# A change to a kernel

A Trainium2 kernel in raw Bass for eight cores. Each change is traced through the code before it is run; then its result is given, and at the end why.

## The inputs

From the reference program:

~~~python
D_MODEL = 1024
BATCH = 16
SEQ = 4096
DEPTH = 1
GRID_W = 64
CTX_LEN = 256
POOL_WIDTH = 512
POOL_WINDOWS = (2, 4, 8, 16)
POOL_GROUPS = len(POOL_WINDOWS)
POOL_GC = POOL_WIDTH // POOL_GROUPS
N_HEADS = 16
N_KV_HEADS = 4
GROUP = N_HEADS // N_KV_HEADS
HEAD_DIM = 64
ATTN_WIDTH = N_HEADS * HEAD_DIM
KV_WIDTH = N_KV_HEADS * HEAD_DIM
WINDOW = 128
Q_BLOCK = 128
ROPE_BASE = 10000.0
ROPE_AXIS_DIM = HEAD_DIM // 2
EPS = 1e-6
NEG_INF = -1e30
SPLITS = (POOL_WIDTH, POOL_WIDTH, ATTN_WIDTH, KV_WIDTH, KV_WIDTH, ATTN_WIDTH, 2 * D_MODEL)
IN_WIDTH = POOL_WIDTH * 2 + ATTN_WIDTH * 2 + KV_WIDTH * 2 + 2 * D_MODEL
K_OFF = 2 * POOL_WIDTH + ATTN_WIDTH
V_OFF = K_OFF + KV_WIDTH
kernel_name = "hybrid_pool_window_gqa_dit_block"
def setup_inputs(seed: int = 0) -> dict:
    key = jax.random.key(seed)
    ks = jax.random.split(key, 16)
    f32 = jnp.float32
    nrm = lambda k, shp, s: jax.random.normal(k, shp, f32) * s
    return {
        "x": nrm(ks[0], (BATCH, SEQ, D_MODEL), 1.0),
        "c": nrm(ks[1], (BATCH, D_MODEL), 1.0),
        "ctx": nrm(ks[2], (BATCH, CTX_LEN, D_MODEL), 1.0),
        "c_ctx": nrm(ks[3], (D_MODEL,), 1.0),
        "w_mod": nrm(ks[4], (DEPTH, D_MODEL, 3 * D_MODEL), 0.5 * D_MODEL ** -0.5),
        "b_mod": nrm(ks[5], (DEPTH, 3 * D_MODEL), 0.02),
        "norm_pre_g": 1.0 + nrm(ks[6], (DEPTH, D_MODEL), 0.05),
        "norm_post_g": 1.0 + nrm(ks[7], (DEPTH, D_MODEL), 0.05),
        "w_in": nrm(ks[8], (DEPTH, D_MODEL, IN_WIDTH), D_MODEL ** -0.5),
        "pool_w": nrm(ks[9], (DEPTH, POOL_GROUPS, POOL_GC, POOL_GC), POOL_GC ** -0.5),
        "pool_scale": 0.5 + nrm(ks[10], (DEPTH, POOL_WIDTH), 0.1),
        "sink": nrm(ks[11], (DEPTH, N_HEADS), 0.5),
        "w_branch_a": nrm(ks[12], (DEPTH, POOL_WIDTH, D_MODEL), POOL_WIDTH ** -0.5),
        "w_branch_b": nrm(ks[13], (DEPTH, ATTN_WIDTH, D_MODEL), ATTN_WIDTH ** -0.5),
        "w_out": nrm(ks[14], (DEPTH, D_MODEL, D_MODEL), D_MODEL ** -0.5),
    }
~~~

## The kernel

This version passes the check below. Parts that the changes do not touch are left out, as marked.

~~~python
import numpy as np
from contextlib import ExitStack
import concourse.bass as bass
import concourse.mybir as mybir
from concourse.ap import AP
from concourse.bass_utils import run_bass_kernel_spmd
F32 = mybir.dt.float32
BF16 = mybir.dt.bfloat16
AF = mybir.ActivationFunctionType
ALU = mybir.AluOpType
D = 1024
NCORES = 8
BPC = 2
CTX = 256
EPS = 1e-6
HP = [0, 4, 1, 5, 2, 6, 3, 7, 8, 12, 9, 13, 10, 14, 11, 15]
POOL_WINDOWS = (2, 4, 8, 16)
ENGINES = ("pe", "act", "dve", "pool", "sp")
class Buf:
    __slots__ = ("name", "last_w", "readers", "excl", "touch")
    def __init__(self, name, excl=False):
        self.name = name
        self.last_w = None
        self.readers = []
        self.touch = 0
        self.excl = excl
class Tracker:
    def __init__(self):
        self.ops = {e: [] for e in ENGINES}
        self.count = {}
        self.known = {e: {} for e in ENGINES}
        self.snap = {}
        self.opn = 0
    def _need(self, eng, ev, waits):
        if ev is None:
            return
        key, val = ev
        if eng == "pe" and key == "pe":
            return
        if self.known[eng].get(key, 0) >= val:
            return
        if val > self.count.get(key, 0):
            raise RuntimeError(f"pending event {ev} needed by {eng}")
        waits[key] = max(waits.get(key, 0), val)
    def _apply_waits(self, eng, waits):
        kn = self.known[eng]
        for key, val in waits.items():
            if kn.get(key, 0) < val:
                kn[key] = val
            sn = self.snap.get((key, val))
            if sn:
                for k2, v2 in sn.items():
                    if kn.get(k2, 0) < v2:
                        kn[k2] = v2
    def emit(self, eng, fn, reads=(), writes=(), inc=True, dma_sem=None):
        waits = {}
        self.opn += 1
# ... lines 58 to 86 left out
        for b in writes:
            b.last_w = ev
            b.readers = []
        self.ops[eng].append((sorted(waits.items()), fn, incspec))
        return ev
    def barrier(self):
        allv = dict(self.count)
        for eng in ENGINES:
            waits = {}
            for key, val in allv.items():
                if val > 0 and self.known[eng].get(key, 0) < val:
                    if eng == "pe" and key == "pe":
                        continue
                    waits[key] = val
            self._apply_waits(eng, waits)
            if waits:
                self.ops[eng].append((sorted(waits.items()), None, None))
    def final_wait(self, eng, keys):
        waits = {k: self.count[k] for k in keys if self.count.get(k, 0) > 0}
        self._apply_waits(eng, waits)
        self.ops[eng].append((sorted(waits.items()), None, None))
    def replay_engine(self, eng, eobj, sems):
        for waits, fn, incspec in self.ops[eng]:
            for key, val in waits:
                eobj.wait_ge(sems[key], val)
            if fn is None:
                continue
            ins = fn(eobj)
            if incspec is not None:
                ins.then_inc(sems[incspec[0]], incspec[1])
# ... lines 117 to 146 left out
def build_program(L, STOP=0):
    NT = L // 128
    nc = bass.Bass("TRN2", target_bir_lowering=False)
    def din(name, shape):
        return nc.dram_tensor(name, list(shape), F32, kind="ExternalInput").ap()
# ... lines 152 to 169 left out
    y_d = nc.dram_tensor("y", [BPC, L, D], F32, kind="ExternalOutput").ap()
    ggs_d = nc.dram_tensor("gg_scr", [BPC, D], F32, kind="ExternalOutput").ap()
    tr = Tracker()
    E = tr.emit
    es = ExitStack()
    semkeys = list(ENGINES)
    def pstep(t):
        return t[:].ap[0][0]
    def view(t, off, dims):
        a = t[:]
        return AP(a.tensor, a.offset + off, [[a.ap[0][0], 128]] + [list(d) for d in dims])
    def pview(t, p0, pn, off, dims):
        a = t[p0:p0 + pn]
        return AP(a.tensor, a.offset + off, [[a.ap[0][0], pn]] + [list(d) for d in dims])
    with es:
        def sb(name, shape, dt, stack=es):
            return stack.enter_context(nc.sbuf_tensor("s_" + name, list(shape), dt))
        Wtok = sb("Wtok", [128, 8, 3072], BF16)
        Wfeat = sb("Wfeat", [128, 8, 2560], BF16)
        Wa = sb("Wa", [128, 4, D], BF16)
        Wb = sb("Wb", [128, 8, D], BF16)
        Wo = sb("Wo", [128, 8, D], BF16)
        Wp = sb("Wp", [128, 4, 128], BF16)
        ident = sb("ident", [128, 128], BF16)
        band = sb("band", [128, 640], BF16)
        mh = sb("mh", [128, 1], F32)
        gs = sb("gs", [128, 32], F32)
        sh = sb("sh", [128, 32], F32)
        gg = sb("gg", [128, D], F32)
        esink = sb("esink", [128, 16], F32)
        kTc = sb("kTc", [128, 2, CTX], BF16)
        vc = sb("vc", [128, 2, 4, 66], BF16)
        NPB = 7
        pball = es.enter_context(nc.psum_tensor("pball", [128, NPB * 512], F32))
        tbank = es.enter_context(nc.psum_tensor("tbank", [128, 1024], BF16))
        pbuf = [Buf(f"pb{i}", excl=True) for i in range(NPB)]
        tbuf = Buf("tbank", excl=True)
        busy = set()
        def claim(js):
            tr.opn += 1
            for j in js:
                pbuf[j].touch = tr.opn
        def next_bank():
            j = min((q for q in range(NPB) if q not in busy), key=lambda q: pbuf[q].touch)
            claim([j])
            return pball[:, j * 512:(j + 1) * 512], pbuf[j]
        def next_pair():
            j = min((q for q in range(NPB - 1) if not busy & {q, q + 1}), key=lambda q: max(pbuf[q].touch, pbuf[q + 1].touch))
            claim([j, j + 1])
            return j, [pbuf[j], pbuf[j + 1]]
        def hold_pair():
            j, bufs = next_pair()
            busy.update((j, j + 1))
            return j, bufs
        def release(j):
            busy.difference_update((j, j + 1))
        def pbv(j, off, dims):
            return view(pball, j * 512 + off, dims)
        B = {}
        def bf(name):
            if name not in B:
                B[name] = Buf(name)
            return B[name]
        dma_sems = []
        def dsem(name):
            if name not in dma_sems:
                dma_sems.append(name)
            return name
        E("pool", lambda e: e.memset(mh[:], -0.5), writes=[bf("mh")])
        def ld(dst_ap, src_ap, bname):
            s_ = dsem("d_" + bname)
            E("sp", lambda e: e.dma_start(out=dst_ap, in_=src_ap), writes=[bf(bname)], dma_sem=s_)
        with ExitStack() as ps_:
            identf = sb("identf", [128, 128], F32, ps_)
            NS = 5
            stg = [sb(f"stg{i}", [128, 1536], F32, ps_) for i in range(NS)]
            pscl = sb("pscl", [128, 512], F32, ps_)
            sinkb = sb("sinkb", [128, 16], F32, ps_)
            E("pool", lambda e: e.memset(identf[:], 0.0), writes=[bf("identf")])
            E("pool", lambda e: e.affine_select(out=identf[:], in_=identf[:], pattern=[[-1, 128]],
                                                compare_op=ALU.not_equal, fill=1.0, base=0, channel_multiplier=1),
              reads=[bf("identf")], writes=[bf("identf")])
            E("pool", lambda e: e.tensor_copy(out=ident[:], in_=identf[:]), reads=[bf("identf")], writes=[bf("ident")])
            ld(pscl[:], pscale_d.partition_broadcast(128), "pscl")
            ld(sinkb[:], sink_d.partition_broadcast(128), "sinkb")
            cast_rr = {"i": 0, "s": 0}
            def load_cast(dst_ap, src_ap, n, dst_buf, mul_ap=None):
                si = cast_rr["s"] % NS
                cast_rr["s"] += 1
                sbuf_ = bf(f"stg{si}")
                s_ = dsem(f"d_stg{si}")
                E("sp", lambda e: e.dma_start(out=stg[si][:, 0:n], in_=src_ap), writes=[sbuf_], dma_sem=s_)
                if mul_ap is not None:
                    E("dve", lambda e: e.tensor_tensor(out=dst_ap, in0=stg[si][:, 0:n], in1=mul_ap, op=ALU.mult),
                      reads=[sbuf_, bf("pscl")], writes=[dst_buf])
# ... lines 265 to 302 left out
            def load_wmod(blk):
                wi = blk % 2
                E("sp", lambda e: e.dma_start(
                    out=wst[wi][:], in_=wmod_d[:, blk * 512:(blk + 1) * 512].rearrange("(k p) n -> p k n", p=128)),
                  writes=[bf(f"wst{wi}")], dma_sem=dsem(f"d_wst{wi}"))
# ... lines 308 to 362 left out
        NX = 3
        NR = 3
        NPT = 6
        xs_ = [sb(f"xt{i}", [128, D], F32) for i in range(NX)]
        ropet = [sb(f"ropet{i}", [128, 128], F32) for i in range(NX)]
        xsb = sb("xsb", [128, D], BF16)
        hT = [sb(f"hT{i}", [128, 8, 128], BF16) for i in range(3)]
        qrot = sb("qrot", [128, D], BF16)
        yb = sb("yb", [128, D], BF16)
        krot = sb("krot", [128, 256], BF16)
        rt1 = sb("rt1", [128, 512], F32)
        rt2 = sb("rt2", [128, 512], F32)
        qT = sb("qT", [128, 8, 128], BF16)
        kT = [sb(f"kT{i}", [128, 2, 128], BF16) for i in range(NR)]
        Vr = [sb(f"Vr{i}", [128, 4, 66], BF16) for i in range(NR)]
        xa = [sb(f"xa{i}", [128, 512], BF16) for i in range(NR)]
        ttmp = sb("ttmp", [128, 512], BF16)
        Gb = sb("Gb", [128, D], BF16)
        Gbr = sb("Gbr", [128, 512], F32)
        Ga = sb("Ga", [128, 512], BF16)
        Tm = sb("Tm", [128, 2, 512], BF16)
        PT = [sb(f"PT{i}", [128, 2, 512], BF16) for i in range(NPT)]
        pooled = sb("pooled", [128, 512], BF16)
        ybT = sb("ybT", [128, 8, 128], BF16)
        mgT = sb("mgT", [128, 8, 128], BF16)
        mu = [sb(f"mu{i}", [128, 512], F32) for i in range(2)]
        mv = sb("mv", [128, 512], F32)
        small = sb("small", [128, 64], F32)
        for i in range(NR):
            E("pool", lambda e, i=i: e.memset(Vr[i][:, :, 64:66], 1.0), writes=[bf(f"Vr{i}")])
        E("pool", lambda e: e.memset(vc[:, :, :, 64:66], 1.0), writes=[bf("vc")])
        c_eps1 = float(D * EPS)
        c_eps2 = float(D * 16.0 * EPS)
# ... lines 396 to 401 left out
        NW = len(work)
        def issue_load(k):
            if k >= NW:
                return
            kind, b, i = work[k]
            slot = k % NX
            src = ctx_d if kind == "ctx" else x_d
            E("sp", lambda e: e.dma_start(out=xs_[slot][:], in_=src[b, i * 128:(i + 1) * 128, :]),
              writes=[bf(f"xt{slot}")], dma_sem=dsem(f"d_x{slot}"))
            if kind == "lat":
                E("sp", lambda e: e.dma_start(out=ropet[slot][:], in_=rope_d[i]), writes=[bf(f"ropet{slot}")],
                  dma_sem=dsem(f"d_rope{slot}"))
        def norm_stat(k):
            if k >= NW:
                return
            xt = xs_[k % NX]
            xb = bf(f"xt{k % NX}")
            E("act", lambda e: e.activation(out=xsb[:], in_=xt[:], func=AF.Square, accum_out=small[:, 0:1]),
              reads=[xb], writes=[bf("xsb"), bf("ss")])
            E("dve", lambda e: e.tensor_scalar_add(out=small[:, 1:2], in0=small[:, 0:1], scalar1=c_eps1), reads=[bf("ss")], writes=[bf("ssb")])
            E("pool", lambda e: e.tensor_tensor(out=small[:, 2:3], in0=small[:, 1:2], in1=mh[:], op=ALU.pow),
              reads=[bf("ssb"), bf("mh")], writes=[bf("rstd")])
        def norm_scale(k):
            if k >= NW:
                return
            xt = xs_[k % NX]
            E("act", lambda e: e.activation(out=xsb[:], in_=xt[:], func=AF.Copy, scale=small[:, 2:3]),
              reads=[bf(f"xt{k % NX}"), bf("rstd")], writes=[bf("xsb")])
        def norm_T(k):
            if k >= NW:
                return
            h3 = k % 3
            j = 2 if work[k][0] == "ctx" else work[k][1]
            for c in range(8):
                E("pe", lambda e, c=c: e.transpose(out=tbank[:, c * 128:(c + 1) * 128], in_=xsb[:, c * 128:(c + 1) * 128], identity=ident[:]),
                  reads=[bf("xsb"), bf("ident")], writes=[tbuf], inc=(c == 7))
            for c in range(8):
                E("dve", lambda e, c=c: e.tensor_scalar(out=hT[h3][:, c, :], in0=tbank[:, c * 128:(c + 1) * 128],
                                                        scalar1=gs[:, c * 4 + j:c * 4 + j + 1], scalar2=sh[:, c * 4 + j:c * 4 + j + 1],
                                                        op0=ALU.mult, op1=ALU.add),
                  reads=[tbuf, bf("gs"), bf("sh")], writes=[bf(f"hT{h3}_{c}")])
        def proj_tok(k, nb):
            pb, pbb = next_bank()
            h3 = k % 3
            for c in range(8):
                E("pe", lambda e, c=c: e.matmul(out=pb, lhsT=hT[h3][:, c, :], rhs=Wtok[:, c, nb * 512:(nb + 1) * 512],
                                                start=(c == 0), stop=(c == 7)),
                  reads=[bf(f"hT{h3}_{c}"), bf("Wtok")], writes=[pbb], inc=(c == 7))
            return pb, pbb
        def rope(pb, pbb, nheads, rslot, out_t, out_off, out_buf):
            n = nheads * 64
            rb = bf(f"ropet{rslot}")
            cc = view(ropet[rslot], 0, [[0, nheads], [1, 64]])
            po = pb.offset
            E("dve", lambda e: e.tensor_tensor(out=view(rt1, 0, [[64, nheads], [1, 64]]), in0=AP(pb.tensor, po, [pb.ap[0], [64, nheads], [1, 64]]), in1=cc, op=ALU.mult),
              reads=[pbb, rb], writes=[bf("rt1")])
            for a in range(2):
                E("dve", lambda e, a=a: e.tensor_tensor(out=view(rt2, 32 * a, [[64, nheads], [16, 2], [1, 16]]),
                                                        in0=AP(pb.tensor, po + 32 * a + 16, [pb.ap[0], [64, nheads], [-16, 2], [1, 16]]),
                                                        in1=view(ropet[rslot], 64 + 32 * a, [[0, nheads], [16, 2], [1, 16]]), op=ALU.mult),
                  reads=[pbb, rb], writes=[bf(f"rt2_{a}")])
            E("pool", lambda e: e.tensor_tensor(out=out_t[:, out_off:out_off + n], in0=rt1[:, 0:n], in1=rt2[:, 0:n], op=ALU.add),
              reads=[bf("rt1"), bf("rt2_0"), bf("rt2_1")], writes=[out_buf])
        def v_copy(pb, pbb, dst, dbuf):
            E("act", lambda e: e.activation(out=dst, in_=AP(pb.tensor, pb.offset + 256, [pb.ap[0], [64, 4], [1, 64]]), func=AF.Copy),
              reads=[pbb], writes=[dbuf])
        def do_kv(k):
            ring = k % NR
            pb, pbb = proj_tok(k, 2)
            rope(pb, pbb, 4, k % NX, krot, 0, bf("krot"))
            v_copy(pb, pbb, Vr[ring][:, :, 0:64], bf(f"Vr{ring}"))
        def do_kT(k):
            ring = k % NR
            for c in range(2):
                E("pe", lambda e, c=c: e.transpose(out=tbank[:, c * 128:(c + 1) * 128], in_=krot[:, c * 128:(c + 1) * 128], identity=ident[:]),
                  reads=[bf("krot"), bf("ident")], writes=[tbuf], inc=(c == 1))
            E("dve", lambda e: e.tensor_copy(out=view(kT[ring], 0, [[1, 256]]), in_=tbank[:, 0:256]), reads=[tbuf], writes=[bf(f"kT{ring}")])
        def do_xa(k):
            ring = k % NR
            pb, pbb = proj_tok(k, 3)
            E("act", lambda e: e.activation(out=xa[ring][:], in_=pb, func=AF.Copy), reads=[pbb], writes=[bf(f"xa{ring}")])
        def do_q(k, nb):
            pb, pbb = proj_tok(k, nb)
            rope(pb, pbb, 8, k % NX, qrot, nb * 512, bf(f"qrot{nb}"))
        def do_qT(k):
            for c in range(8):
                E("pe", lambda e, c=c: e.transpose(out=tbank[:, c * 128:(c + 1) * 128], in_=qrot[:, c * 128:(c + 1) * 128], identity=ident[:]),
                  reads=[bf(f"qrot{c // 4}"), bf("ident")], writes=[tbuf], inc=(c == 7))
            E("dve", lambda e: e.tensor_copy(out=view(qT, 0, [[1, 1024]]), in_=tbank[:, :]), reads=[tbuf], writes=[bf("qT")])
        def stage_ctx(k):
            t = work[k][2]
            pb, pbb = proj_tok(k, 2)
            E("act", lambda e: e.activation(out=krot[:], in_=AP(pb.tensor, pb.offset, [pb.ap[0], [1, 256]]), func=AF.Copy), reads=[pbb], writes=[bf("krot")])
            v_copy(pb, pbb, vc[:, t, :, 0:64], bf("vc"))
            for c in range(2):
                E("pe", lambda e, c=c: e.transpose(out=tbank[:, c * 128:(c + 1) * 128], in_=krot[:, c * 128:(c + 1) * 128], identity=ident[:]),
                  reads=[bf("krot"), bf("ident")], writes=[tbuf], inc=(c == 1))
            E("dve", lambda e: e.tensor_copy(out=kTc[:, :, t * 128:(t + 1) * 128], in_=view(tbank, 0, [[128, 2], [1, 128]])),
              reads=[tbuf], writes=[bf("kTc")])
        pt_next = [0]
        late_out = []
        def attend(k):
            _, b, i = work[k]
            ring, rprev, rnext = k % NR, (k - 1) % NR, (k + 1) % NR
            slot = k % NX
            h3 = k % 3
            nk = k + 1 if i < NT - 1 else None
            blocks = {"self": (kT[ring], bf(f"kT{ring}"), 0, 128, Vr[ring], bf(f"Vr{ring}"), 0, None)}
            if i > 0:
                blocks["prev"] = (kT[rprev], bf(f"kT{rprev}"), 0, 128, Vr[rprev], bf(f"Vr{rprev}"), 0, 1)
            if i < NT - 1:
                blocks["next"] = (kT[rnext], bf(f"kT{rnext}"), 0, 128, Vr[rnext], bf(f"Vr{rnext}"), 0, -1)
            for t in range(2):
                blocks[f"c{t}"] = (kTc, bf("kTc"), t * 128, CTX, vc, bf("vc"), t * 264, None)
            held = {0: {}, 1: {}}
            def qk(p, name):
                if name not in blocks:
                    return
                kt, kb, koff, kpitch, _, _, _, tri = blocks[name]
                j, bufs = next_pair()
                for par in range(2):
                    rhs_q = pview(qT, 64 * par, 64, p * 512, [[128, 4], [1, 128]])
                    lk = pview(kt, 64 * par, 64, p * kpitch + koff, [[1, 128]])
                    E("pe", lambda e, par=par, rhs_q=rhs_q, lk=lk: e.matmul(out=pbv(j, par * 512, [[1, 512]]), lhsT=lk, rhs=rhs_q, start=True, stop=True),
                      reads=[kb, bf("qT")], writes=[bufs[par]])
                s = pt_next[0] % NPT
                pt_next[0] += 1
                held[p][name] = s
                E("act", lambda e: e.activation(out=view(PT[s], 0, [[1, 1024]]), in_=pbv(j, 0, [[1, 1024]]), func=AF.Exp, scale=0.125),
                  reads=bufs, writes=[bf(f"PT{s}")])
                if tri is not None:
                    E("pool", lambda e: e.affine_select(out=view(PT[s], 0, [[128, 8], [1, 128]]), in_=view(PT[s], 0, [[128, 8], [1, 128]]),
                                                        pattern=[[0, 8], [-tri, 128]], compare_op=ALU.is_ge, fill=0.0, base=0,
                                                        channel_multiplier=tri),
                      reads=[bf(f"PT{s}")], writes=[bf(f"PT{s}")])
            def pv(p):
                j, bufs = hold_pair()
                names = list(held[p])
                for par in range(2):
                    for r in range(4):
                        for ti, name in enumerate(names):
                            _, _, _, _, vt, vb, voff, _ = blocks[name]
                            s = held[p][name]
                            last = ti == len(names) - 1
                            E("pe", lambda e, par=par, r=r, ti=ti, s=s, vt=vt, voff=voff, last=last: e.matmul(
                                out=pbv(j, par * 512 + r * 128, [[1, 65]]), lhsT=PT[s][:, par, r * 128:(r + 1) * 128],
                                rhs=view(vt, voff + (2 * p + par) * 66, [[1, 65]]), start=(ti == 0), stop=last),
                              reads=[bf(f"PT{s}"), vb], writes=[bufs[par]], inc=(r == 3 and last))
                d0 = 8 + 16 * p
                den = view(small, d0, [[4, 2], [1, 4]])
                E("dve", lambda e: e.tensor_tensor(out=den, in0=pbv(j, 64, [[512, 2], [128, 4]]),
                                                   in1=view(esink, 8 * p, [[1, 2], [2, 4]]), op=ALU.add),
                  reads=bufs + [bf("esink")], writes=[bf(f"den{p}")])
                E("dve", lambda e: e.reciprocal(out=small[:, d0 + 8:d0 + 16], in_=small[:, d0:d0 + 8]), reads=[bf(f"den{p}")], writes=[bf(f"rec{p}")])
                E("pool", lambda e: e.tensor_tensor(out=view(Gbr, 0, [[256, 2], [64, 4], [1, 64]]), in0=view(Gb, p * 512, [[64, 2], [128, 4], [1, 64]]),
                                                    in1=view(small, d0 + 8, [[4, 2], [1, 4], [0, 64]]), op=ALU.mult),
                  reads=[bf("Gb0"), bf("Gb1"), bf(f"rec{p}")], writes=[bf("Gbr")])
                def fin():
                    release(j)
                    E("dve", lambda e: e.tensor_tensor(out=view(yb, p * 512, [[64, 2], [128, 4], [1, 64]]), in0=pbv(j, 0, [[512, 2], [128, 4], [1, 64]]),
                                                       in1=view(Gbr, 0, [[256, 2], [64, 4], [1, 64]]), op=ALU.mult),
                      reads=bufs + [bf("Gbr")], writes=[bf(f"yb{p}")])
                return fin
            def feat_group(ch0):
                pb, pbb = next_bank()
                for c4 in range(4):
                    ch = ch0 + c4
                    for c in range(8):
                        E("pe", lambda e, c4=c4, ch=ch, c=c: e.matmul(
                            out=pb[:, c4 * 128:(c4 + 1) * 128], lhsT=Wfeat[:, c, ch * 128:(ch + 1) * 128], rhs=hT[h3][:, c, :],
                            start=(c == 0), stop=(c == 7)),
                          reads=[bf(f"hT{h3}_{c}"), bf("Wfeat")], writes=[pbb], inc=(c == 7 and c4 == 3))
                return pb, pbb
            def silu_gate(pb, pbb, dst, dbuf):
                E("act", lambda e: e.activation(out=ttmp[:], in_=pb, func=AF.Tanh, scale=0.5), reads=[pbb], writes=[bf("ttmp")])
                E("dve", lambda e: e.scalar_tensor_tensor(out=dst, in0=ttmp[:], scalar=1.0, in1=pb, op0=ALU.add, op1=ALU.mult),
                  reads=[bf("ttmp"), pbb], writes=[dbuf])
            def do_gb(nb):
                pb, pbb = proj_tok(k, 4 + nb)
                silu_gate(pb, pbb, Gb[:, nb * 512:(nb + 1) * 512], bf(f"Gb{nb}"))
            def do_ga():
                pb, pbb = feat_group(0)
                silu_gate(pb, pbb, Ga[:], bf("Ga"))
            def do_gm(half, rd):
                pb, pbb = feat_group(4 + half * 8 + rd * 4)
                E("act", lambda e: e.activation(out=Tm[:, half, :], in_=pb, func=AF.Tanh, scale=0.5), reads=[pbb], writes=[bf(f"Tm{half}")])
            def do_pool1():
                pb, pbb = next_bank()
                for g in range(4):
                    def mm(rs, c0, c1, boff, start, stop, g=g):
                        E("pe", lambda e: e.matmul(out=pb[:, g * 128 + c0:g * 128 + c1], lhsT=xa[rs][:, g * 128:(g + 1) * 128],
                                                   rhs=band[:, boff:boff + c1 - c0], start=start, stop=stop),
                          reads=[bf(f"xa{rs}"), bf("band")], writes=[pbb], inc=(g == 3 and rs == (rnext if i < NT - 1 else rprev)))
                    mid, edge = g * 128, 512 + g * 32
                    if i == 0:
                        mm(ring, 0, 8, edge, True, True)
                        mm(ring, 8, 128, mid + 8, True, False)
                    elif i == NT - 1:
                        mm(ring, 120, 128, edge + 8, True, True)
                        mm(ring, 0, 120, mid, True, False)
                    else:
                        mm(ring, 0, 128, mid, True, False)
                    if i > 0:
                        mm(rprev, 0, 8, edge + 16, False, i == NT - 1)
                    if i < NT - 1:
                        mm(rnext, 120, 128, edge + 24, False, True)
                E("dve", lambda e: e.tensor_copy(out=pooled[:], in_=pb), reads=[pbb], writes=[bf("pooled")])
            def do_pool2():
                pb, pbb = next_bank()
                for g in range(4):
                    E("pe", lambda e, g=g: e.matmul(out=pb[:, g * 128:(g + 1) * 128], lhsT=Wp[:, g, :], rhs=pooled[:, g * 128:(g + 1) * 128],
                                                    start=True, stop=True),
                      reads=[bf("pooled"), bf("Wp")], writes=[pbb], inc=(g == 3))
                E("dve", lambda e: e.tensor_tensor(out=pooled[:], in0=pb, in1=Ga[:], op=ALU.mult),
                  reads=[pbb, bf("Ga")], writes=[bf("pooled")])
            def do_A(rd):
                pa, pab = next_bank()
                for c4 in range(4):
                    cd = rd * 4 + c4
                    for c in range(4):
                        E("pe", lambda e, c4=c4, cd=cd, c=c: e.matmul(out=pa[:, c4 * 128:(c4 + 1) * 128], lhsT=Wa[:, c, cd * 128:(cd + 1) * 128],
                                                                     rhs=pooled[:, c * 128:(c + 1) * 128], start=(c == 0), stop=(c == 3)),
                          reads=[bf("pooled"), bf("Wa")], writes=[pab], inc=(c == 3 and c4 == 3))
                E("dve", lambda e: e.scalar_tensor_tensor(out=mu[rd][:], in0=Tm[:, 0, :], scalar=1.0, in1=pa, op0=ALU.add, op1=ALU.mult),
                  reads=[bf("Tm0"), pab], writes=[bf(f"mu{rd}")])
            def do_B(rd):
                pbk, pbkb = next_bank()
                for c4 in range(4):
                    cd = rd * 4 + c4
                    for c in range(8):
                        E("pe", lambda e, c4=c4, cd=cd, c=c: e.matmul(out=pbk[:, c4 * 128:(c4 + 1) * 128], lhsT=Wb[:, c, cd * 128:(cd + 1) * 128],
                                                                     rhs=ybT[:, c, :], start=(c == 0), stop=(c == 7)),
                          reads=[bf(f"ybT{c // 4}"), bf("Wb")], writes=[pbkb], inc=(c == 7 and c4 == 3))
                E("dve", lambda e: e.scalar_tensor_tensor(out=mv[:], in0=Tm[:, 1, :], scalar=1.0, in1=pbk, op0=ALU.add, op1=ALU.mult),
                  reads=[bf("Tm1"), pbkb], writes=[bf("mv")])
                E("pool", lambda e: e.tensor_tensor(out=view(mgT, rd * 512, [[1, 512]]), in0=mu[rd][:], in1=mv[:], op=ALU.add),
                  reads=[bf(f"mu{rd}"), bf("mv")], writes=[bf(f"mgT{rd}")])
            def do_ybT():
                for c in range(8):
                    E("pe", lambda e, c=c: e.transpose(out=tbank[:, c * 128:(c + 1) * 128], in_=yb[:, c * 128:(c + 1) * 128], identity=ident[:]),
                      reads=[bf(f"yb{c // 4}"), bf("ident")], writes=[tbuf], inc=(c == 7))
                for hh in range(2):
                    E("dve", lambda e, hh=hh: e.tensor_copy(out=view(ybT, hh * 512, [[1, 512]]), in_=tbank[:, hh * 512:(hh + 1) * 512]),
                      reads=[tbuf], writes=[bf(f"ybT{hh}")])
            def do_out():
                j, bufs = hold_pair()
                for kh in range(2):
                    for nb in range(2):
                        for c in range(4 * kh, 4 * kh + 4):
                            E("pe", lambda e, nb=nb, c=c: e.matmul(out=pbv(j, nb * 512, [[1, 512]]), lhsT=mgT[:, c, :], rhs=Wo[:, c, nb * 512:(nb + 1) * 512],
                                                                   start=(c == 0), stop=(c == 7)),
                              reads=[bf(f"mgT{c // 4}"), bf("Wo")], writes=[bufs[nb]], inc=(c == 7))
                E("act", lambda e: e.activation(out=xsb[:], in_=pbv(j, 0, [[1, 1024]]), func=AF.Square, accum_out=small[:, 3:4]),
                  reads=bufs, writes=[bf("xsb"), bf("ss2")])
                E("dve", lambda e: e.tensor_scalar_add(out=small[:, 5:6], in0=small[:, 3:4], scalar1=c_eps2), reads=[bf("ss2")], writes=[bf("ss2s")])
                E("pool", lambda e: e.tensor_tensor(out=small[:, 6:7], in0=small[:, 5:6], in1=mh[:], op=ALU.pow),
                  reads=[bf("ss2s"), bf("mh")], writes=[bf("r2")])
                def fin():
                    release(j)
                    for nb in range(2):
                        sc_, scb = (mv, bf("mv")) if nb else (Gbr, bf("Gbr"))
                        E("dve", lambda e, nb=nb, sc_=sc_: e.scalar_tensor_tensor(out=sc_[:], in0=pbv(j, nb * 512, [[1, 512]]), scalar=small[:, 6:7],
                                                                                 in1=gg[:, nb * 512:(nb + 1) * 512], op0=ALU.mult, op1=ALU.mult),
                          reads=[bufs[nb], bf("r2"), bf("gg")], writes=[scb])
                        E("pool", lambda e, nb=nb, sc_=sc_: e.tensor_tensor(out=xs_[slot][:, nb * 512:(nb + 1) * 512], in0=xs_[slot][:, nb * 512:(nb + 1) * 512],
                                                                           in1=sc_[:], op=ALU.add),
                          reads=[scb, bf(f"xt{slot}")], writes=[bf(f"xt{slot}")])
                    E("sp", lambda e: e.dma_start(out=y_d[b, i * 128:(i + 1) * 128, :], in_=xs_[slot][:]), reads=[bf(f"xt{slot}")],
                      writes=[bf(f"xt{slot}")], dma_sem=dsem(f"d_y{slot}"))
                return fin
            qk(0, "self")
            if nk is not None:
                do_kv(nk)
            qk(0, "prev")
            fin = late_out.pop()() if late_out else None
            qk(0, "c0")
            if nk is not None:
                do_kT(nk)
                do_q(nk, 0)
            if fin is not None:
                fin()
            issue_load(k + 2)
            qk(0, "next")
            if nk is not None:
                do_q(nk, 1)
            qk(0, "c1")
            if nk is not None:
                do_xa(nk)
            qk(1, "self")
            do_gb(0)
            fin0 = pv(0)
            qk(1, "prev")
            do_gb(1)
            do_pool1()
            qk(1, "next")
            fin0()
            do_ga()
            qk(1, "c0")
            do_gm(0, 0)
            qk(1, "c1")
            do_pool2()
            if nk is not None:
                do_qT(nk)
            norm_stat(k + 2)
            do_gm(1, 0)
            fin1 = pv(1)
            do_A(0)
            do_gm(0, 1)
            norm_scale(k + 2)
            fin1()
            do_ybT()
            do_A(1)
            do_B(0)
            norm_T(k + 2)
            do_gm(1, 1)
            do_B(1)
            late_out.append(do_out)
            if nk is None:
                late_out.pop()()()
        def fetch(k):
            issue_load(k)
            norm_stat(k)
            norm_scale(k)
            norm_T(k)
        issue_load(1)
        fetch(0)
        norm_stat(1)
        norm_scale(1)
        norm_T(1)
        for k in range(NW):
            kind, b, i = work[k]
            if kind == "ctx":
                if i == 0:
                    E("sp", lambda e, b=b: e.dma_start(out=gg[:], in_=ggs_d[b:b + 1, :].partition_broadcast(128)),
                      reads=[bf("ggs")], writes=[bf("gg")], dma_sem=dsem("d_gg"))
                stage_ctx(k)
                fetch(k + 2)
                continue
            if i == 0:
                do_kv(k)
                do_q(k, 0)
                do_q(k, 1)
                do_kT(k)
                do_xa(k)
                do_qT(k)
            attend(k)
        tr.final_wait("sp", [k for k in dma_sems if k.startswith("d_y")])
        print("sbuf remaining", nc.sbuf_bytes_remaining, {e: len(tr.ops[e]) for e in ENGINES})
        sems = {}
        for k in list(ENGINES) + dma_sems:
            sems[k] = es.enter_context(nc.semaphore(k))
        with nc.Block() as block:
            @block.sync
            def _(e):
                tr.replay_engine("sp", e, sems)
            @block.scalar
            def _(e):
                tr.replay_engine("act", e, sems)
            @block.vector
            def _(e):
                tr.replay_engine("dve", e, sems)
            @block.gpsimd
            def _(e):
                tr.replay_engine("pool", e, sems)
            @block.tensor
            def _(e):
                tr.replay_engine("pe", e, sems)
# ... lines 769 to 802 left out
_PROGRAMS = {}
# ... lines 804 to 809 left out
    Bn, L, _ = x.shape
# ... lines 811 to 831 left out
def kernel(**inputs):
    return kernel_impl(**inputs)
~~~

## The check

Each version is built for the chip and then run in the instruction-level simulator with its race detector on. The run must end, and the outputs must be finite and agree with the reference within bounds. A version can fail by a data race, a semaphore race, a deadlock, NaN or inf, wrong values, a read of memory that it has not written, or a refusal by the build. The simulator fills memory that was never written with NaN and refuses most reads of bytes that still belong to an earlier tile.

## Change 1, to the kernel above

~~~diff
--- before.py
+++ after.py
@@ -190,7 +190,6 @@
         Wb = sb("Wb", [128, 8, D], BF16)
         Wo = sb("Wo", [128, 8, D], BF16)
         Wp = sb("Wp", [128, 4, 128], BF16)
-        ident = sb("ident", [128, 128], BF16)
         band = sb("band", [128, 640], BF16)
         mh = sb("mh", [128, 1], F32)
         gs = sb("gs", [128, 32], F32)
@@ -199,11 +198,9 @@
         esink = sb("esink", [128, 16], F32)
         kTc = sb("kTc", [128, 2, CTX], BF16)
         vc = sb("vc", [128, 2, 4, 66], BF16)
-        NPB = 7
+        NPB = 8
         pball = es.enter_context(nc.psum_tensor("pball", [128, NPB * 512], F32))
-        tbank = es.enter_context(nc.psum_tensor("tbank", [128, 1024], BF16))
         pbuf = [Buf(f"pb{i}", excl=True) for i in range(NPB)]
-        tbuf = Buf("tbank", excl=True)
         busy = set()
         def claim(js):
             tr.opn += 1
@@ -240,16 +237,10 @@
             s_ = dsem("d_" + bname)
             E("sp", lambda e: e.dma_start(out=dst_ap, in_=src_ap), writes=[bf(bname)], dma_sem=s_)
         with ExitStack() as ps_:
-            identf = sb("identf", [128, 128], F32, ps_)
             NS = 5
             stg = [sb(f"stg{i}", [128, 1536], F32, ps_) for i in range(NS)]
             pscl = sb("pscl", [128, 512], F32, ps_)
             sinkb = sb("sinkb", [128, 16], F32, ps_)
-            E("pool", lambda e: e.memset(identf[:], 0.0), writes=[bf("identf")])
-            E("pool", lambda e: e.affine_select(out=identf[:], in_=identf[:], pattern=[[-1, 128]],
-                                                compare_op=ALU.not_equal, fill=1.0, base=0, channel_multiplier=1),
-              reads=[bf("identf")], writes=[bf("identf")])
-            E("pool", lambda e: e.tensor_copy(out=ident[:], in_=identf[:]), reads=[bf("identf")], writes=[bf("ident")])
             ld(pscl[:], pscale_d.partition_broadcast(128), "pscl")
             ld(sinkb[:], sink_d.partition_broadcast(128), "sinkb")
             cast_rr = {"i": 0, "s": 0}
@@ -380,7 +371,7 @@
         Gb = sb("Gb", [128, D], BF16)
         Gbr = sb("Gbr", [128, 512], F32)
         Ga = sb("Ga", [128, 512], BF16)
-        Tm = sb("Tm", [128, 2, 512], BF16)
+        Tm = sb("Tm", [128, 3, 512], BF16)
         PT = [sb(f"PT{i}", [128, 2, 512], BF16) for i in range(NPT)]
         pooled = sb("pooled", [128, 512], BF16)
         ybT = sb("ybT", [128, 8, 128], BF16)
@@ -427,19 +418,23 @@
             xt = xs_[k % NX]
             E("act", lambda e: e.activation(out=xsb[:], in_=xt[:], func=AF.Copy, scale=small[:, 2:3]),
               reads=[bf(f"xt{k % NX}"), bf("rstd")], writes=[bf("xsb")])
+        def turn(name, out, src, reads, writes):
+            E("sp", lambda e: e.dma_start_transpose(out=out, in_=src), reads=reads, writes=writes, dma_sem=dsem("t_" + name))
         def norm_T(k):
+            if k >= NW:
+                return
+            h3 = k % 3
+            turn(f"x{h3}", hT[h3][:], xsb[:], [bf("xsb")], [bf(f"hT{h3}_{c}") for c in range(8)])
+        def modulate(k):
             if k >= NW:
                 return
             h3 = k % 3
             j = 2 if work[k][0] == "ctx" else work[k][1]
             for c in range(8):
-                E("pe", lambda e, c=c: e.transpose(out=tbank[:, c * 128:(c + 1) * 128], in_=xsb[:, c * 128:(c + 1) * 128], identity=ident[:]),
-                  reads=[bf("xsb"), bf("ident")], writes=[tbuf], inc=(c == 7))
-            for c in range(8):
-                E("dve", lambda e, c=c: e.tensor_scalar(out=hT[h3][:, c, :], in0=tbank[:, c * 128:(c + 1) * 128],
+                E("dve", lambda e, c=c: e.tensor_scalar(out=hT[h3][:, c, :], in0=hT[h3][:, c, :],
                                                         scalar1=gs[:, c * 4 + j:c * 4 + j + 1], scalar2=sh[:, c * 4 + j:c * 4 + j + 1],
                                                         op0=ALU.mult, op1=ALU.add),
-                  reads=[tbuf, bf("gs"), bf("sh")], writes=[bf(f"hT{h3}_{c}")])
+                  reads=[bf(f"hT{h3}_{c}"), bf("gs"), bf("sh")], writes=[bf(f"hT{h3}_{c}")])
         def proj_tok(k, nb):
             pb, pbb = next_bank()
             h3 = k % 3
@@ -472,10 +467,7 @@
             v_copy(pb, pbb, Vr[ring][:, :, 0:64], bf(f"Vr{ring}"))
         def do_kT(k):
             ring = k % NR
-            for c in range(2):
-                E("pe", lambda e, c=c: e.transpose(out=tbank[:, c * 128:(c + 1) * 128], in_=krot[:, c * 128:(c + 1) * 128], identity=ident[:]),
-                  reads=[bf("krot"), bf("ident")], writes=[tbuf], inc=(c == 1))
-            E("dve", lambda e: e.tensor_copy(out=view(kT[ring], 0, [[1, 256]]), in_=tbank[:, 0:256]), reads=[tbuf], writes=[bf(f"kT{ring}")])
+            turn(f"k{ring}", kT[ring][:], krot[:], [bf("krot")], [bf(f"kT{ring}")])
         def do_xa(k):
             ring = k % NR
             pb, pbb = proj_tok(k, 3)
@@ -483,21 +475,14 @@
         def do_q(k, nb):
             pb, pbb = proj_tok(k, nb)
             rope(pb, pbb, 8, k % NX, qrot, nb * 512, bf(f"qrot{nb}"))
-        def do_qT(k):
-            for c in range(8):
-                E("pe", lambda e, c=c: e.transpose(out=tbank[:, c * 128:(c + 1) * 128], in_=qrot[:, c * 128:(c + 1) * 128], identity=ident[:]),
-                  reads=[bf(f"qrot{c // 4}"), bf("ident")], writes=[tbuf], inc=(c == 7))
-            E("dve", lambda e: e.tensor_copy(out=view(qT, 0, [[1, 1024]]), in_=tbank[:, :]), reads=[tbuf], writes=[bf("qT")])
+        def do_qT(k, nb):
+            turn(f"q{nb}", qT[:, nb * 4:nb * 4 + 4, :], qrot[:, nb * 512:(nb + 1) * 512], [bf(f"qrot{nb}")], [bf(f"qT{nb}")])
         def stage_ctx(k):
             t = work[k][2]
             pb, pbb = proj_tok(k, 2)
             E("act", lambda e: e.activation(out=krot[:], in_=AP(pb.tensor, pb.offset, [pb.ap[0], [1, 256]]), func=AF.Copy), reads=[pbb], writes=[bf("krot")])
             v_copy(pb, pbb, vc[:, t, :, 0:64], bf("vc"))
-            for c in range(2):
-                E("pe", lambda e, c=c: e.transpose(out=tbank[:, c * 128:(c + 1) * 128], in_=krot[:, c * 128:(c + 1) * 128], identity=ident[:]),
-                  reads=[bf("krot"), bf("ident")], writes=[tbuf], inc=(c == 1))
-            E("dve", lambda e: e.tensor_copy(out=kTc[:, :, t * 128:(t + 1) * 128], in_=view(tbank, 0, [[128, 2], [1, 128]])),
-              reads=[tbuf], writes=[bf("kTc")])
+            turn("kc", kTc[:, :, t * 128:(t + 1) * 128], krot[:], [bf("krot")], [bf("kTc")])
         pt_next = [0]
         late_out = []
         def attend(k):
@@ -514,26 +499,30 @@
             for t in range(2):
                 blocks[f"c{t}"] = (kTc, bf("kTc"), t * 128, CTX, vc, bf("vc"), t * 264, None)
             held = {0: {}, 1: {}}
-            def qk(p, name):
-                if name not in blocks:
-                    return
-                kt, kb, koff, kpitch, _, _, _, tri = blocks[name]
-                j, bufs = next_pair()
-                for par in range(2):
-                    rhs_q = pview(qT, 64 * par, 64, p * 512, [[128, 4], [1, 128]])
-                    lk = pview(kt, 64 * par, 64, p * kpitch + koff, [[1, 128]])
-                    E("pe", lambda e, par=par, rhs_q=rhs_q, lk=lk: e.matmul(out=pbv(j, par * 512, [[1, 512]]), lhsT=lk, rhs=rhs_q, start=True, stop=True),
-                      reads=[kb, bf("qT")], writes=[bufs[par]])
-                s = pt_next[0] % NPT
-                pt_next[0] += 1
-                held[p][name] = s
-                E("act", lambda e: e.activation(out=view(PT[s], 0, [[1, 1024]]), in_=pbv(j, 0, [[1, 1024]]), func=AF.Exp, scale=0.125),
-                  reads=bufs, writes=[bf(f"PT{s}")])
-                if tri is not None:
-                    E("pool", lambda e: e.affine_select(out=view(PT[s], 0, [[128, 8], [1, 128]]), in_=view(PT[s], 0, [[128, 8], [1, 128]]),
-                                                        pattern=[[0, 8], [-tri, 128]], compare_op=ALU.is_ge, fill=0.0, base=0,
-                                                        channel_multiplier=tri),
-                      reads=[bf(f"PT{s}")], writes=[bf(f"PT{s}")])
+            def qk(*which):
+                todo = [(p, name) for p, name in which if name in blocks]
+                got = []
+                for p, name in todo:
+                    kt, kb, koff, kpitch, _, _, _, _ = blocks[name]
+                    j, bufs = next_pair()
+                    got.append((j, bufs))
+                    for par in range(2):
+                        rhs_q = pview(qT, 64 * par, 64, p * 512, [[128, 4], [1, 128]])
+                        lk = pview(kt, 64 * par, 64, p * kpitch + koff, [[1, 128]])
+                        E("pe", lambda e, j=j, par=par, rhs_q=rhs_q, lk=lk: e.matmul(out=pbv(j, par * 512, [[1, 512]]), lhsT=lk, rhs=rhs_q, start=True, stop=True),
+                          reads=[kb, bf(f"qT{p}")], writes=[bufs[par]], inc=(par == 1))
+                for (p, name), (j, bufs) in zip(todo, got):
+                    tri = blocks[name][7]
+                    s = pt_next[0] % NPT
+                    pt_next[0] += 1
+                    held[p][name] = s
+                    E("act", lambda e, s=s, j=j: e.activation(out=view(PT[s], 0, [[1, 1024]]), in_=pbv(j, 0, [[1, 1024]]), func=AF.Exp, scale=0.125),
+                      reads=bufs, writes=[bf(f"PT{s}")])
+                    if tri is not None:
+                        E("pool", lambda e, s=s, tri=tri: e.affine_select(out=view(PT[s], 0, [[128, 8], [1, 128]]), in_=view(PT[s], 0, [[128, 8], [1, 128]]),
+                                                                         pattern=[[0, 8], [-tri, 128]], compare_op=ALU.is_ge, fill=0.0, base=0,
+                                                                         channel_multiplier=tri),
+                          reads=[bf(f"PT{s}")], writes=[bf(f"PT{s}")])
             def pv(p):
                 j, bufs = hold_pair()
                 names = list(held[p])
@@ -584,7 +573,8 @@
                 silu_gate(pb, pbb, Ga[:], bf("Ga"))
             def do_gm(half, rd):
                 pb, pbb = feat_group(4 + half * 8 + rd * 4)
-                E("act", lambda e: e.activation(out=Tm[:, half, :], in_=pb, func=AF.Tanh, scale=0.5), reads=[pbb], writes=[bf(f"Tm{half}")])
+                t = half * (1 + rd)
+                E("act", lambda e: e.activation(out=Tm[:, t, :], in_=pb, func=AF.Tanh, scale=0.5), reads=[pbb], writes=[bf(f"Tm{t}")])
             def do_pool1():
                 pb, pbb = next_bank()
                 for g in range(4):
@@ -632,17 +622,12 @@
                         E("pe", lambda e, c4=c4, cd=cd, c=c: e.matmul(out=pbk[:, c4 * 128:(c4 + 1) * 128], lhsT=Wb[:, c, cd * 128:(cd + 1) * 128],
                                                                      rhs=ybT[:, c, :], start=(c == 0), stop=(c == 7)),
                           reads=[bf(f"ybT{c // 4}"), bf("Wb")], writes=[pbkb], inc=(c == 7 and c4 == 3))
-                E("dve", lambda e: e.scalar_tensor_tensor(out=mv[:], in0=Tm[:, 1, :], scalar=1.0, in1=pbk, op0=ALU.add, op1=ALU.mult),
-                  reads=[bf("Tm1"), pbkb], writes=[bf("mv")])
+                E("dve", lambda e: e.scalar_tensor_tensor(out=mv[:], in0=Tm[:, 1 + rd, :], scalar=1.0, in1=pbk, op0=ALU.add, op1=ALU.mult),
+                  reads=[bf(f"Tm{1 + rd}"), pbkb], writes=[bf("mv")])
                 E("pool", lambda e: e.tensor_tensor(out=view(mgT, rd * 512, [[1, 512]]), in0=mu[rd][:], in1=mv[:], op=ALU.add),
                   reads=[bf(f"mu{rd}"), bf("mv")], writes=[bf(f"mgT{rd}")])
-            def do_ybT():
-                for c in range(8):
-                    E("pe", lambda e, c=c: e.transpose(out=tbank[:, c * 128:(c + 1) * 128], in_=yb[:, c * 128:(c + 1) * 128], identity=ident[:]),
-                      reads=[bf(f"yb{c // 4}"), bf("ident")], writes=[tbuf], inc=(c == 7))
-                for hh in range(2):
-                    E("dve", lambda e, hh=hh: e.tensor_copy(out=view(ybT, hh * 512, [[1, 512]]), in_=tbank[:, hh * 512:(hh + 1) * 512]),
-                      reads=[tbuf], writes=[bf(f"ybT{hh}")])
+            def do_ybT(p):
+                turn(f"y{p}", ybT[:, p * 4:p * 4 + 4, :], yb[:, p * 512:(p + 1) * 512], [bf(f"yb{p}")], [bf(f"ybT{p}")])
             def do_out():
                 j, bufs = hold_pair()
                 for kh in range(2):
@@ -669,65 +654,71 @@
                     E("sp", lambda e: e.dma_start(out=y_d[b, i * 128:(i + 1) * 128, :], in_=xs_[slot][:]), reads=[bf(f"xt{slot}")],
                       writes=[bf(f"xt{slot}")], dma_sem=dsem(f"d_y{slot}"))
                 return fin
-            qk(0, "self")
+            prior = late_out.pop() if late_out else None
+            qk((0, "self"), (0, "prev"))
             if nk is not None:
                 do_kv(nk)
-            qk(0, "prev")
-            fin = late_out.pop()() if late_out else None
-            qk(0, "c0")
+                do_kT(nk)
+            if prior:
+                prior[0](0)
+            qk((0, "c0"), (0, "c1"))
+            if prior:
+                prior[0](1)
             if nk is not None:
-                do_kT(nk)
                 do_q(nk, 0)
+            qk((0, "next"), (1, "self"))
+            fin = prior[1]() if prior else None
+            fin0 = pv(0)
             if fin is not None:
                 fin()
             issue_load(k + 2)
-            qk(0, "next")
+            qk((1, "prev"), (1, "c0"))
             if nk is not None:
                 do_q(nk, 1)
-            qk(0, "c1")
+            do_gb(0)
+            fin0()
+            do_ybT(0)
+            if nk is not None:
+                do_qT(nk, 0)
+                do_qT(nk, 1)
+            qk((1, "c1"), (1, "next"))
+            do_gb(1)
             if nk is not None:
                 do_xa(nk)
-            qk(1, "self")
-            do_gb(0)
-            fin0 = pv(0)
-            qk(1, "prev")
-            do_gb(1)
+            do_ga()
+            norm_stat(k + 2)
             do_pool1()
-            qk(1, "next")
-            fin0()
-            do_ga()
-            qk(1, "c0")
             do_gm(0, 0)
-            qk(1, "c1")
+            norm_scale(k + 2)
+            norm_T(k + 2)
+            fin1 = pv(1)
             do_pool2()
-            if nk is not None:
-                do_qT(nk)
-            norm_stat(k + 2)
             do_gm(1, 0)
-            fin1 = pv(1)
+            fin1()
+            do_ybT(1)
             do_A(0)
             do_gm(0, 1)
-            norm_scale(k + 2)
-            fin1()
-            do_ybT()
+            modulate(k + 2)
             do_A(1)
-            do_B(0)
-            norm_T(k + 2)
             do_gm(1, 1)
-            do_B(1)
-            late_out.append(do_out)
+            late_out.append((do_B, do_out))
             if nk is None:
-                late_out.pop()()()
+                late_out.pop()
+                do_B(0)
+                do_B(1)
+                do_out()()
         def fetch(k):
             issue_load(k)
             norm_stat(k)
             norm_scale(k)
             norm_T(k)
+            modulate(k)
         issue_load(1)
         fetch(0)
         norm_stat(1)
         norm_scale(1)
         norm_T(1)
+        modulate(1)
         for k in range(NW):
             kind, b, i = work[k]
             if kind == "ctx":
@@ -743,7 +734,8 @@
                 do_q(k, 1)
                 do_kT(k)
                 do_xa(k)
-                do_qT(k)
+                do_qT(k, 0)
+                do_qT(k, 1)
             attend(k)
         tr.final_wait("sp", [k for k in dma_sems if k.startswith("d_y")])
         print("sbuf remaining", nc.sbuf_bytes_remaining, {e: len(tr.ops[e]) for e in ENGINES})
~~~

### Trace

1. Hunks in order.
   - `ident`, `identf` and their fills go; `tbank`/`tbuf` go; `NPB` becomes 8.
   - `Tm` gets three planes.
   - `turn` adds SP DMA transposes on semaphores `t_*`. `norm_T` is now one turn into `hT`, and `modulate` scales `hT` in place.
   - `do_kT`, `do_qT(k, nb)`, `stage_ctx` and `do_ybT(p)` use turns. `qT` is tracked as `qT0`/`qT1`.
   - `qk` takes several (p, name) pairs: all matmuls first, then the exponentials, with `inc` only at par 1.
   - `do_gm` writes plane `half * (1 + rd)`; `do_B` reads plane `1 + rd`.
   - The `attend` schedule is reordered. `do_B` moves into the following tile through `late_out`, with `do_out`.
   - `fetch`, the prologue and the i == 0 block call the new forms.

2. PSUM space. `pball` is 8*512*4 = 16384 bytes per partition. The Trainium skill's PSUM page gives 8 banks of 2 KiB, which is 16384. With `tbank` gone it fits exactly. `next_pair` ranges over j = 0..6, so pair 6-7 ends at bank 7.

3. Do the two pairs of one `qk` overlap? The first pair is claimed with a fresh touch. In `qk((1, "prev"), (1, "c0"))` only `pv(0)`'s pair is held, since `fin()` has released the other. With {3,4} held, groups 0-2 and 5-7 remain; with {1,2} held, bank 0 and banks 3-7 remain. A pair disjoint from the first always exists and has the older touch. Closed by `claim([j, j + 1])` and the `max(touch)` key.

4. `qk` increments. Par 0 has no increment; par 1 follows on the same engine with one. The Trainium skill's TensorE page says matmuls start and end in program order, so the par 1 increment covers par 0. How `emit` numbers an event without an increment is in left-out lines.

5. PT slots, middle tile. Issue order for p = 0 is self, prev, c0, c1, next, taking five slots from s; (1, self) takes the sixth. `pv(0)` is emitted next, then (1, prev) reuses slot s with the WAR on `PT{s}` recorded. Six slots suffice.

6. Gate planes. `do_gm(1,0)` writes plane 1 and `do_gm(1,1)` plane 2. In the next tile `prior[0](0)` reads plane 1 and `prior[0](1)` plane 2, both before that tile's `do_gm`. `do_gm(0,0)` and `do_gm(0,1)` share plane 0, with `do_A(0)` between them. `ybT` and `mu` are likewise rewritten only after both deferred calls. These hold.

7. Turns. All come from SP, so they form one of the streams that the DMA page distinguishes; the corruption it warns of needs two. Dtype is bf16 and 128 partitions is a multiple of 16. `t_kc` is used twice in succession, but both turns write `kTc`, so the second needs the first's event. Whether the builder takes a three-dimensional `out` is not settled by the printed lines.

8. The first `attend`: work 0 and 1 are ctx tiles, so k = 2, i = 0, and `late_out` is empty. The order is `qk((0,"self"),(0,"prev"))`, `do_kv(3)`, `do_kT(3)`, `qk` of c0 and c1, `do_q(3,0)`, `qk` of next and (1, self), then `fin0 = pv(0)`. Inside `pv(0)`, the Pool instruction reads `in0=view(Gb, p * 512, ...)`, which for p = 0 is `Gb[:, 0:512]`. Who has written those bytes?

9. The printed writer of `Gb` is `silu_gate` called from `do_gb(nb)`, and `do_gb(0)` now stands after `pv(0)`, `fin`, `issue_load`, the next `qk` and `do_q(nk, 1)`. Before the change `do_gb(0)` came directly before `pv(0)`. Nothing in the prologue or the i == 0 block (`do_kv`, `do_q`, `do_kT`, `do_xa`, `do_qT`) writes `Gb`. No memset of it is printed; the printed ones fill `mh`, `Vr` and `vc`. `reads=[bf("Gb0"), bf("Gb1"), ...]` finds `last_w` None, and `_need` returns at `if ev is None`. No wait is made, and Pool reads bytes that `Gb` has never received.

10. What lies in those bytes? `Gb` is allocated after the preparation stack closes. The buffers before it take 12288 (`xt`) + 1536 (`ropet`) + 2048 + 6144 + 2048 + 2048 + 512 + 4096 + 2048 + 1536 + 1584 (`Vr`) + 3072 + 1024, which is 39984 bytes. The preparation region holds, at one time or another, five `stg` of 6144 = 30720, `pscl` 2048, `sinkb` 64 and the `wst` buffers, loaded as [128, 8, 512] fp32 by the printed DMA. If `Gb` reuses that region, its bytes are old weight data; otherwise they are the simulator's NaN fill. Both cases are a read of bytes that the tile does not own yet. If such a read were let through, random bf16 patterns or the fill would still put NaN into `Gbr`, and `fin0` would carry it to `yb0`.

11. Later tiles. From the second on, `pv(0)` uses the previous tile's `Gb0`, a stale gate. Also `fin()` of the prior output writes `Gbr` for nb = 0 after `pv(0)` filled it and before `fin0()` reads it, so the gate product is destroyed. The tracker orders these in emission order, so there is no race; the values are wrong.

12. `qT` as well. `do_qT(nk, 1)` rewrites chunks 4-7 before `qk((1, "c1"), (1, "next"))`, which reads `pview(qT, ..., p * 512, ...)` with p = 1. Those scores use the next tile's queries. This is another wrong value, present from the first tile but after step 9.

13. `pv(1)` reads `Gb[:, 512:1024]` after `do_gb(1)`, so that half holds. `do_xa(nk)` precedes `do_pool1`, and `fin()` precedes `issue_load(k + 2)`, which reuses the slot.

14. Forecast. Three faults hold on every schedule: the unwritten `Gb` read at k = 2, the `Gbr` overwrite, and the early `qT1` rewrite. The first met is Pool's read of `Gb` before any write, so a refused uninitialised or stale read is expected. NaN in the output is the next likeliest report, wrong values after that.

Verdict before the run: it reads memory that it has not written, or goes out of bounds (chance of passing: 2 in 100).

### Result

The version read memory that it had not written, or went out of bounds.

~~~text
RuntimeError: Attempt to read data for sbuf tensor s_Gb (id: 67) accessed memory that's potentially conflicting with
  - s_screp1 (line 186, 
~~~

## Trying a fix

Step 9 found it: `s_Gb` (id 67) is read by `pv(0)` before `do_gb(0)`, over old bytes of `s_screp1`; the message is cut there. `do_gb(0)` must come before `pv(0)`. Steps 11 and 12 require `fin()` before `pv(0)` and `do_qT(nk, 1)` after the last `qk`.

~~~diff
--- before.py
+++ after.py
@@ -669,18 +669,18 @@
             qk((0, "next"), (1, "self"))
             fin = prior[1]() if prior else None
-            fin0 = pv(0)
+            do_gb(0)
             if fin is not None:
                 fin()
+            fin0 = pv(0)
             issue_load(k + 2)
             qk((1, "prev"), (1, "c0"))
             if nk is not None:
                 do_q(nk, 1)
-            do_gb(0)
             fin0()
             do_ybT(0)
+            qk((1, "c1"), (1, "next"))
             if nk is not None:
                 do_qT(nk, 0)
                 do_qT(nk, 1)
-            qk((1, "c1"), (1, "next"))
             do_gb(1)
             if nk is not None:
~~~

`Gb0` is now written before its read, `Gbr` has no writer between `pv(0)` and `fin0()`, and every p = 1 score is taken before `qT1` is replaced. Only one PSUM pair is held at a time, and PT order is unchanged. The remaining risk is the layout that a transpose gives a three-dimensional `out`, which the first fault could have hidden, together with left-out tracker lines; a pass is likelier than not. Chance of passing: 80 in 100.

The patched version passed the check.

The run confirms the moves of the one hunk together, not on a chip; none was tested alone, so the moves for `Gbr` and `qT1` are not proven separately. Step 11 requires only that `fin()` does not write `Gbr` between `pv(0)` and `fin0()`; placing it before `pv(0)` is one way to do that. The patch cures the fault and keeps the DMA turns, the paired `qk` and the deferred `do_B`. It gives up `pv(0)` standing between the deferred output's matmuls and its `fin()`. `do_qT(nk, 0)` also moved behind the last `qk`, which its `qT0` does not need.

## Why change 1 failed

The deciding rule is in the stated check: the simulator refuses most reads of bytes that still belong to an earlier tile, and it refused this one. The earlier kernel was protected by `do_gb(0)` standing directly before `fin0 = pv(0)`.

A chip would be harmed too (not run): by the code, the `p` = 0 half of the first tile is gated with leftover bytes, and `pv(0)` of every later tile reads the previous tile's `Gb0`.

The trace in hindsight. Step 9 decided it, and the run of the patched version agrees.

Step 10 goes too far with "its bytes are old weight data". The message names `s_screp1`, which is not printed, so its contents are unknown, and "would still put NaN into `Gbr`" is unsupported. Its sums, 39984 and 30720 + 2048 + 64, recount correctly. The result settles its doubt: `Gb` lies on bytes that an earlier tensor used.

Steps 4, 5, 7, 9 and 11 lean on the left-out part of `emit`; step 8 on the left-out `work` list. The doubt of step 7 about a three-dimensional `out` is settled by the pass.

Steps 11 and 12 are sound by the code but were masked by the stop, and no run showed either fault. The patched version has neither: `fin()` precedes `pv(0)`, and `do_qT(nk, 1)` follows the last p = 1 scores.

To carry over. When a change reorders a software-pipelined schedule, check for each producer and consumer whose relative order changes that the producer of the value consumed is still emitted first, in every trip. In the first trip this tracker has no wait to make on a buffer that has no writer yet, and in later trips it can order the consumer only after the previous trip's write, which leaves a stale value. Then check that shared scratch such as `Gbr` and `qT` is not rewritten between its fill and its last read.
